# A change to a kernel

A Trainium2 kernel in Tile. Each change is traced through the code before it is run; then its result is given, and at the end why.

## The inputs

From the reference program:

~~~python
D_MODEL = 2048
BATCH = 1
SEQ = 256
DEPTH = 2
GRID_W = 64
CTX_LEN = 256
N_EVEN = (DEPTH + 1) // 2
N_ODD = DEPTH // 2
CONV_W = 3 * D_MODEL // 4
CONV_K = 31
SSM_W = D_MODEL // 4
SSM_P = 16
SSM_G = SSM_W // SSM_P
SSM_N = 64
EVEN_IN = 2 * CONV_W + SSM_W
EVEN_MIX = CONV_W + SSM_W
SGU_W = D_MODEL
SGU_CHUNK = 128
SGU_HEADS = 8
SGU_HD = SGU_W // SGU_HEADS
D_FF = 2 * D_MODEL
RMS_EPS = 1e-6
LN_EPS = 1e-5
kernel_name = 'hybrid_conv_s5_sgu_dit_block'
_first_inputs = setup_inputs
_narrow_inputs = setup_inputs
~~~

The reference program's inputs, by name, type and shape:

~~~text
x: float32 [1, 256, 2048]
c: float32 [1, 2048]
ctx: float32 [1, 256, 2048]
c_ctx: float32 [2048]
ada_w: float32 [2, 2048, 12288]
ada_b: float32 [2, 12288]
norm_g: float32 [2, 2, 2048]
final_g: float32 [2048]
e_w_in: float32 [1, 2048, 3584]
e_conv_w: float32 [1, 31, 1536]
e_conv_b: float32 [1, 1536]
e_ln_g: float32 [1, 1536]
e_ln_b: float32 [1, 1536]
s5_a_re: float32 [1, 2, 32, 64]
s5_a_im: float32 [1, 2, 32, 64]
s5_log_step: float32 [1, 2, 32]
s5_b_re: float32 [1, 2, 32, 64, 16]
s5_b_im: float32 [1, 2, 32, 64, 16]
s5_c_re: float32 [1, 2, 32, 16, 64]
s5_c_im: float32 [1, 2, 32, 16, 64]
s5_d: float32 [1, 512]
s5_glu_w: float32 [1, 512, 512]
s5_glu_b: float32 [1, 512]
e_w_out: float32 [1, 2048, 2048]
o_w_in: float32 [1, 2048, 4096]
o_ln_g: float32 [1, 2048]
o_ln_b: float32 [1, 2048]
o_sgu_w: float32 [1, 8, 128, 128]
o_sgu_b: float32 [1, 8, 128]
o_w_out: float32 [1, 2048, 2048]
f_w_in: float32 [2, 2048, 8192]
f_conv_w: float32 [2, 3, 3, 8192]
f_conv_b: float32 [2, 8192]
f_w_out: float32 [2, 4096, 2048]
~~~

## The kernel

This version passes the check below. Parts that the changes do not touch are left out, as marked.

~~~python
from contextlib import ExitStack
import numpy as np
import concourse.bass as bass
import concourse.tile as tile
from concourse import mybir
F32 = mybir.dt.float32
F32R = mybir.dt.float32r
I32 = mybir.dt.int32
AF = mybir.ActivationFunctionType
OP = mybir.AluOpType
PSUM = bass.MemoryType.PSUM
D = 2048
KT = D // 128
CW = 1536
CT = CW // 128
MAGIC = 12582912.0
AHEAD = 250
RAW = 4
EARLY = 4
RAWS = 2
NT = 2
AH0 = (0, 100, 50)
CH = ((0, 4), (4, 4), (8, 4), (12, 4))
ORDER = (6, 4, 5)
RC = {0: 3.0, 6: 2.5, 4: 2.5, 5: 2.5}
RS = {4: 2.0, 5: 2.0, 7: 0.4, 8: 2.2}
LD = 160
NB = LD // 2
PE1 = 3
PE2 = 1000000000
PE3 = 4
PE0 = 4
PE4 = 1000000000
ADA_G = 0
PE5 = 2
AHEAD2 = 200
HOLD = 5
HP1 = 30
HP2 = 100
HP3 = 100
HP4 = 1000
PF = 0.62
PO = 0.0
ADA_E = {6: 2.0, 4: 1.2, 5: 1.2}
ADA_C = 0.6
ADA_EO = 1.6
ADA_F0 = [((0.3, 0.48), (0.0, 0.44)), (0.0, 1.0)]
ADA_B = (0, 4, 0)
ADA_O1 = (0.0, 0.8)
ADA_O2 = (0.0, 0.7)
ADA_F1 = [((0.0, 0.54), (0.0, 0.5)), (0.0, 0.0)]
TWO_PI = 6.283185307179586
class Builder:
    def __init__(self, tc, A, out, ctx):
        self.tc, self.nc, self.A, self.out, self.ctx = tc, tc.nc, A, out, ctx
        e = ctx.enter_context
        self.cp = e(tc.tile_pool(name="cp", bufs=1))
        self.wp = e(tc.tile_pool(name="wp", bufs=1))
        self.xp = e(tc.tile_pool(name="xp", bufs=1))
        self.sp = e(tc.tile_pool(name="sp", bufs=2))
        self.dp = e(tc.tile_pool(name="dp", bufs=2, space=bass.MemoryType.DRAM))
        self.pp = e(tc.tile_pool(name="pp", bufs=1, space=PSUM))
        self.bg = []
        self.credit = 0.0
        self.pq = []
        self.cv = []
        self.ccredit = 0.0
        self.split_n = 0
        self.pool_every = 4
        self.ahead = AHEAD
    def const(self, name, shape, src=None, dtype=F32, eng=None):
        t = self.cp.tile(shape, dtype, name=name)
        if src is not None:
            (eng or self.nc.scalar).dma_start(t, src)
        return t
    def small(self, name, shape, dtype=F32, bufs=2):
        return self.sp.tile(shape, dtype, name=name, tag=name, bufs=bufs)
    def tmp(self, name, shape, dtype=F32):
        return self.tmpp.tile(shape, dtype, name=name, tag=name)
    def mm_bank(self):
        return self.pp.tile([128, 512], F32, name="mm", tag="mm", bufs=4)
    def tp_bank(self):
        return self.pp.tile([128, 512], F32, name="tp", tag="tp", bufs=2)
    def ms_bank(self):
        return self.pp.tile([128, 512], F32, name="ms", tag="ms", bufs=1)
    def ad_bank(self):
        return self.pp.tile([128, 512], F32, name="ad", tag="ad", bufs=1)
    def later(self, fns, cost):
        self.bg += [(cost, f) for f in fns]
    def pump(self, budget):
        self.credit = min(self.credit, 0.0) + budget
        while self.bg and self.credit > 0:
            c, f = self.bg.pop(0)
            self.credit -= c
            f()
    def cpump(self, budget):
        self.ccredit = min(self.ccredit, 0.0) + budget
        while self.cv and self.ccredit > 0:
            c, f = self.cv.pop(0)
            self.ccredit -= c
            f()
    def drain(self):
        while self.bg:
            self.bg.pop(0)[1]()
        self.credit = 0.0
    def split(self, hi, lo, raw):
        nc = self.nc
        nc.scalar.activation(hi, raw, AF.Copy)
        self.split_n += 1
        eng = nc.gpsimd if self.split_n % self.pool_every == 0 else nc.vector
        eng.tensor_sub(lo, raw, hi.bitcast(F32))
    def mm3(self, ps, xh, xl, wh, wl, first, last):
        nc = self.nc
        nc.tensor.matmul(ps, xh, wh, start=first, stop=False)
        nc.tensor.matmul(ps, xh, wl, start=False, stop=False)
        nc.tensor.matmul(ps, xl, wh, start=False, stop=last)
    def groups(self, wap, gs, toks, qs, ada=(0.0, 0.0), rate=None, crate=0.0, width=2, order=None, hold=0,
               hfs=(0, 1)):
        nc = self.nc
        ps = {g: [self.mm_bank() for _ in range(width)] for g in gs}
        steps = len(qs) * len(gs) * len(hfs)
        c0, c1 = 1024 * hfs[0], 1024 * hfs[-1] + 1024
        done = 0
        if order is None:
            order = [(qi, g) for qi in range(len(qs)) for g in gs]
        for qi, g in order:
            q, k0 = qs[qi]
            tq = toks[q] if isinstance(toks, dict) else toks
            if True:
                raw = self.wp.tile([128, 2048], F32, name="raw", tag="raw", bufs=RAW)
                with self.tc.high_priority(self.ahead):
                    nc.sync.dma_start(raw[:, c0:c1], wap[g, q, :, c0:c1])
                for hf in hfs:
                    hi = self.wp.tile([128, 2, 512], F32R, name="hi", tag="hi", bufs=3)
                    lo = self.wp.tile([128, 2, 512], F32R, name="lo", tag="lo", bufs=3)
                    with self.tc.high_priority(self.ahead):
                        self.split(hi.rearrange("p a n -> p (a n)"), lo.rearrange("p a n -> p (a n)"),
                                   raw[:, hf * 1024:(hf + 1) * 1024])
                    for i, (xh, xl, tsl) in enumerate(tq):
                        for a in range(2):
                            kt = k0 + hf * 2 + a
                            self.mm3(ps[g][i], xh[:, kt, tsl], xl[:, kt, tsl], hi[:, a], lo[:, a],
                                     qi == 0 and hf == hfs[0] and a == 0,
                                     qi == len(qs) - 1 and hf == hfs[-1] and a == 1)
                    done += 1
                    if self.pq:
                        self.pq.pop(0)()
                    self.pump(rate if rate is not None else
                              sum(c for c, _ in self.bg) / (steps - done + 1))
                    self.cpump(crate)
                    for k in range(2):
                        if done <= steps - hold:
                            self.ada_pump(0.5 * ada[k], k)
        return ps
    def ada_setup(self, pe, dve):
        self.ada_q = [[i for lv in pe for i in self.ada_items(*lv)], [i for lv in dve for i in self.ada_items_v(*lv)]]
        self.ada_v = dve
        self.ada_credit = [0.0, 0.0]
        self.ada_T = {}
        self.ada_row = {}
    def ada_items(self, l, v):
        nc = self.nc
        st = {}
        def slab(kt):
            def f():
                if kt == 0:
                    st["ps"] = self.ad_bank()
                raw = self.wp.tile([128, 2048], F32, name="raw", tag="raw", bufs=RAW)
                nc.sync.dma_start(raw, self.A["ada_w"][l, v, kt])
                for j in range(4):
                    nc.tensor.matmul(st["ps"][32 * j:32 * j + 32, :], self.cst[:, kt],
                                     raw[:, 512 * j:512 * j + 512], start=kt == 0, stop=kt == KT - 1,
                                     tile_position=(0, 32 * j))
            return f
        def fin():
# ... lines 176 to 178 left out
            if v in (2, 5):
                self.gate_out(l, v, acc)
                return
            tp = self.tp_bank()
            for b in range(4):
                nc.tensor.transpose(tp[:, 128 * b:128 * b + 128], acc[:, 128 * b:128 * b + 128], self.ident)
            t = self.cp.tile([128, 2, 16], F32, name=f"adaT{l}{v}")
# ... lines 186 to 190 left out
    def ada_items_v(self, l, v):
        nc = self.nc
        st = {}
        def open_():
            acc = st["acc"] = self.yp.tile([128, D], F32, name="adacc", tag="adacc", bufs=1)
            nc.gpsimd.memset(acc, 0.0)
            nc.sync.dma_start(acc[0:1], self.A["ada_r"][l, v])
        def slab(i):
            kt, c = i // 2, slice(1024 * (i % 2), 1024 * (i % 2) + 1024)
            def f():
                if i == 0:
                    open_()
                raw = self.yp.tile([128, 1024], F32, name="rawa", tag="rawa", bufs=2)
                nc.sync.dma_start(raw, self.A["ada_w"][l, v, kt, :, c])
                a = st["acc"][:, c]
                nc.vector.scalar_tensor_tensor(a, raw, self.cst[:, kt, 0:1], a, op0=OP.mult, op1=OP.add)
            return f
        def fin():
            acc = st["acc"]
            ps = self.ms_bank()
            for j in range(4):
                nc.tensor.matmul(ps[32 * j:32 * j + 32, :], self.ones[:, :32], acc[:, 512 * j:512 * j + 512],
# ... lines 213 to 215 left out
            if v in (2, 5):
                self.gate_out(l, v, x)
                return
            tp = self.tp_bank()
            for b in range(4):
                nc.tensor.transpose(tp[:, 128 * b:128 * b + 128], x[:, 128 * b:128 * b + 128], self.ident)
            t = self.cp.tile([128, 1, 16], F32, name=f"adaT{l}{v}")
# ... lines 223 to 226 left out
    def ada_pump(self, n, k=0):
        q = self.ada_q[k]
        self.ada_credit[k] = min(self.ada_credit[k] + n, max(n, 4.0))
        while q and self.ada_credit[k] >= q[0][0]:
            c, f = q[0]
            q.pop(0)
            f()
            self.ada_credit[k] -= c
    def ada_until(self, table, key):
        q = self.ada_q[key in self.ada_v]
        while key not in table:
            q.pop(0)[1]()
    def gate_out(self, l, v, x):
        d = self.ada_row[l, v] = self.dp.tile([4, 512], F32, name="rowd", tag="rowd")
        self.nc.sync.dma_start(d, x[0:128:32])
    def gate_row(self, l, v):
        self.ada_until(self.ada_row, (l, v))
        row = self.hp.tile([128, D], F32, name="grow", tag="grow")
        for j in range(4):
            self.nc.sync.dma_start(row[:, 512 * j:512 * j + 512],
                                   self.ada_row[l, v][j:j + 1].to_broadcast([128, 512]))
        return row
    def mod_vecs(self, l, which, s=0):
        self.ada_until(self.ada_T, (l, 3 * which))
        self.ada_until(self.ada_T, (l, 3 * which + 1))
        sh, sc = self.ada_T[l, 3 * which], self.ada_T[l, 3 * which + 1]
        gs = self.small("gs", [128, 16])
        self.nc.vector.scalar_tensor_tensor(gs, sc[:, s], 1.0, self.ng[:, l, which], op0=OP.add, op1=OP.mult)
        return gs, sh[:, s]
    def rsqrt(self, v, w, tag, pool=None):
        nc = self.nc
        pool = pool or self.sp
        def tl(n, dtype=F32):
            return pool.tile([128, w], dtype, name=tag + n, tag=tag + n)
# ... lines 261 to 268 left out
            nc.vector.tensor_mul(t, y, y)
            nc.vector.scalar_tensor_tensor(t, t, -0.5, v, op0=OP.mult, op1=OP.mult)
            nc.vector.scalar_tensor_tensor(r, t, 1.5, y, op0=OP.add, op1=OP.mult)
            y = r
        return r
    def ssq_rms(self, ssq, n, tag):
        V = self.nc.vector
        T, parts = ssq.shape[1], ssq.shape[2]
        s, v, h, i, j, a, r = (self.small(tag + c, [128, T], I32 if c in "ij" else F32) for c in "svhijar")
        V.reduce_sum(s, ssq[:, :, :parts - 1], axis=mybir.AxisListType.X)
        V.tensor_scalar(s, s, n * 1e-6, None, op0=OP.add)
        col = [slice(t, t + 1) for t in range(T)]
        for c, t in zip(col, range(T)):
            V.tensor_scalar(v[:, c], ssq[:, t, parts - 1:], s[:, c], 1.0 / n, op0=OP.add, op1=OP.mult)
        for c in col:
            V.tensor_scalar(i[:, c], v[:, c].bitcast(I32), 1, None, op0=OP.logical_shift_right)
        for c in col:
            V.tensor_scalar(h[:, c], v[:, c], -0.5, None, op0=OP.mult)
        for c in col:
            V.tensor_scalar(j[:, c], i[:, c], -1.0, float(0x5F3759DF), op0=OP.mult, op1=OP.add)
        y = j.bitcast(F32)
        for _ in range(3):
            for c in col:
                V.scalar_tensor_tensor(a[:, c], y[:, c], h[:, c], y[:, c], op0=OP.mult, op1=OP.mult)
            for c in col:
                V.scalar_tensor_tensor(r[:, c], a[:, c], 1.5, y[:, c], op0=OP.add, op1=OP.mult)
            y = r
        return r
    def square_sum(self, src, acc):
        j = self.small("junk", [128, 512], mybir.dt.bfloat16, bufs=1)
        self.nc.scalar.activation(j, src, AF.Square, accum_out=acc)
    def norm_mod(self, h, ssq, l, which, xh, xl):
        nc = self.nc
        gs, sh = self.mod_vecs(l, which)
        with self.tc.high_priority(HP2):
            r = self.ssq_rms(ssq, D, "rn")
        for kc in range(4):
            k = slice(4 * kc, 4 * kc + 4)
            with self.tc.high_priority(HP3 if kc < 1 else HP4):
                self.norm_chunk(4 * kc, 4, [h[:, 0], h[:, 1]], r, gs[:, k], sh[:, k], xh[:, k], xl[:, k])
    def norm_chunk(self, k0, nk, rows, r, gs, sh, xh, xl):
        nc = self.nc
        xr = []
        for t in range(2):
            x = self.small("wk", [128, 512], bufs=4)[:, :128 * nk]
            src = rows[t][:, 128 * k0:128 * (k0 + nk)]
            if t:
                nc.scalar.activation(x, src, AF.Copy, scale=r[:, t:t + 1])
            else:
                nc.vector.tensor_scalar(x, src, r[:, t:t + 1], None, op0=OP.mult)
            xr.append(x)
        for b2 in range(nk // 2):
            tp = self.transposed(xr, 2 * b2)
            for a in range(2):
                kt = b2 * 2 + a
                self.mod_split(xh[:, kt], xl[:, kt], tp[:, a * 256:a * 256 + 256], gs, sh, kt)
    def transposed(self, z, b):
        tp = self.tp_bank()
        for a in range(2):
            for t in range(2):
                c0 = (b + a) * 128
                self.nc.tensor.transpose(tp[:, a * 256 + t * 128:a * 256 + t * 128 + 128], z[t][:, c0:c0 + 128],
                                         self.ident)
        return tp
    def mod_split(self, xh, xl, src, gs, sh, kt):
        nc = self.nc
        nc.scalar.activation(xh, src, AF.Identity, scale=gs[:, kt:kt + 1], bias=sh[:, kt:kt + 1])
        m = self.small("modr", [128, 256])
        if kt % 2:
            nc.scalar.activation(m, src, AF.Identity, scale=gs[:, kt:kt + 1], bias=sh[:, kt:kt + 1])
        else:
            nc.vector.tensor_scalar(m, src, gs[:, kt:kt + 1], sh[:, kt:kt + 1], op0=OP.mult, op1=OP.add)
        nc.vector.tensor_sub(xl, m, xh.bitcast(F32))
    def residual(self, h, ps, g, row, ssq, fg=None):
        nc = self.nc
        c = slice(512 * g, 512 * g + 512)
        for t in range(2):
            m = self.small("wk", [128, 512], bufs=4)
            nc.vector.tensor_mul(m, ps[t], row[:, c])
            nc.vector.tensor_add(h[:, t, c], h[:, t, c], m)
            if ssq is not None:
                self.square_sum(h[:, t, c], ssq[:, t, g:g + 1])
            if fg is not None:
                nc.vector.tensor_mul(h[:, t, c], h[:, t, c], fg[g])
    def out_proj(self, wap, h, row, ah, al, qs, ssq, ada, rate=None, lag=False, fg=None):
        toks = [(ah, al, slice(0, 128)), (ah, al, slice(128, 256))]
        n = len(qs)
        plan = [([0, 1], [(q, g) for g in (0, 1) for q in range(n - 1)] + [(n - 1, 0), (n - 1, 1)])] if lag else \
            [([g], None) for g in (0, 1)]
        for gs, order in plan + [([2], None), ([3], None)]:
            ps = self.groups(wap, gs, toks, qs, ada, rate, order=order, hold=HOLD if gs == [3] else 0)
            for g in gs:
                with self.tc.high_priority(HP1):
                    self.residual(h, ps[g], g, row, ssq, fg)
    def xpair(self):
        return (self.xp.tile([128, KT, 256], F32R, name="xh", tag="xh"),
                self.xp.tile([128, KT, 256], F32R, name="xl", tag="xl"))
    def setup(self):
        nc, A = self.nc, self.A
        self.cT = self.const("cT", [128, 2, 16], A["cT"], eng=nc.sync)
        self.ident = self.const("ident", [128, 128], A["ident"])
        self.ng = self.const("ng", [128, 2, 2, 16], A["norm_g"])
        self.ones = self.cp.tile([128, 128], F32, name="ones")
        nc.gpsimd.memset(self.ones, 1.0)
        sil = self.small("sil", [128, 2, 16], bufs=1)
        nc.scalar.activation(sil, self.cT, AF.Silu)
        self.cst = self.cp.tile([128, 16, 32], F32, name="cst")
        for s in range(2):
            nc.vector.tensor_copy(self.cst[:, :, 16 * s:16 * s + 16],
                                  sil[:, s, :, None].to_broadcast([128, 16, 16]))
        self.ada_setup([(0, 2), (0, 3), (0, 4), (0, 5)], [(1, 1), (1, 0), (1, 2), (1, 4), (1, 3), (1, 5)])
    def row_rms(self, rows, tag):
        ssq = self.small(tag, [128, 2, 4], bufs=1)
        for t in range(2):
            for g in range(4):
                self.square_sum(rows[t][:, 512 * g:512 * g + 512], ssq[:, t, g:g + 1])
        return self.ssq_rms(ssq, D, tag + "r")
    def ada0_items(self, k0, nk):
        nc = self.nc
        st = {}
        n, no = 128 * nk, 8 // nk
        def slab(s):
            def f():
                if s == 0:
                    st["ps"] = self.ad_bank()
                if s % 3:
                    raw = self.wp.tile([128, 2048], F32, name="raw", tag="raw", bufs=RAW)
                else:
                    raw = self.startp.tile([128, 2048], F32, name="raws", tag="raws", bufs=RAWS)
                nc.sync.dma_start(raw, self.A[f"ada0_w{nk}"][k0 // nk, s])
                for o in range(no):
                    for w in range(2):
                        j = 2 * w + o % 2
                        c = (w * no + o) * n
                        nc.tensor.matmul(st["ps"][32 * j:32 * j + 32, :n], self.cst[:, no * s + o],
                                         raw[:, c:c + n], start=s == 0 and o < 2,
                                         stop=s == 16 // no - 1 and o >= no - 2, tile_position=(0, 32 * j))
            return f
        def fin():
            kc, h = k0 // 4, k0 % 4
            acc = self.small("wk", [128, 512], bufs=4)
            nc.scalar.dma_start(acc[:, :n], self.A["ada0_b"][kc, :, 128 * h:128 * h + n])
            nc.vector.tensor_add(acc[:, :n], st["ps"][:, :n], acc[:, :n])
            tp = self.tp_bank()
            for b in range(nk):
                nc.tensor.transpose(tp[:, 128 * b:128 * b + 128], acc[:, 128 * b:128 * b + 128], self.ident)
            if h == 0:
                self.ada0 = (self.cp.tile([128, 2, 2, 4], F32, name=f"ada0T{kc}"),
                             self.cp.tile([128, 2, 4], F32, name=f"ada0g{kc}"))
            t, g = (x[..., h:h + nk] for x in self.ada0)
            src = tp[:, :n].rearrange("p (b w o s r) -> p o w s b r", b=nk, w=2, o=2, s=2, r=16)[:, :, :, :, :, 0]
            for w in range(2):
                nc.vector.tensor_copy(t[:, w], src[:, 0, w])
                nc.vector.tensor_add(t[:, w], t[:, w], src[:, 1, w])
            for s in range(2):
                nc.vector.scalar_tensor_tensor(g[:, s], t[:, 0, s], 1.0, self.ng[:, 0, 0, k0:k0 + nk],
                                               op0=OP.add, op1=OP.mult)
            self.mod0 = [(self.ada0[1][:, s], self.ada0[0][:, 1, s]) for s in range(2)]
        return [slab(k) for k in range(16 // no)] + [fin]
    def exp(self, x, out, tag):
        nc, v = self.nc, self.nc.vector
        w = x.shape[1]
        a = self.tmp(tag + "a", [128, w])
        k = self.tmp(tag + "k", [128, w])
        r = self.tmp(tag + "r", [128, w])
        p = self.tmp(tag + "p", [128, w])
        s = self.tmp(tag + "s", [128, w], I32)
        v.tensor_scalar(a, x, -87.0, 88.0, op0=OP.max, op1=OP.min)
        v.tensor_scalar(k, a, 1.4426950408889634, MAGIC, op0=OP.mult, op1=OP.add)
        v.tensor_scalar(k, k, MAGIC, None, op0=OP.subtract)
        v.scalar_tensor_tensor(r, k, -0.693359375, a, op0=OP.mult, op1=OP.add)
        v.scalar_tensor_tensor(r, k, 2.12194440e-4, r, op0=OP.mult, op1=OP.add)
        co = [1.0 / 5040, 1.0 / 720, 1.0 / 120, 1.0 / 24, 1.0 / 6, 0.5, 1.0]
        v.tensor_scalar(p, r, co[0], None, op0=OP.mult)
        for c in co[1:]:
            v.scalar_tensor_tensor(p, p, c, r, op0=OP.add, op1=OP.mult)
        v.tensor_scalar(s, k, 127.0, 8388608.0, op0=OP.add, op1=OP.mult)
        v.scalar_tensor_tensor(out, p, 1.0, s.bitcast(F32), op0=OP.add, op1=OP.mult)
    def s5_discretize(self):
        nc, A = self.nc, self.A
        v = nc.vector
        par = self.tmp("s5par", [128, 3, 32])
        nc.gpsimd.dma_start(par, A["s5_par"])
        self.s5T = {}
        self.iota = self.const("iota", [128, 128], A["iota"], eng=nc.gpsimd)
        q = self.cp.tile([128, 8, 32], F32, name="s5q")
        abr, abi, fr, fi, m4, u = (q[:, i] for i in range(6))
        self.s5 = dict(abr=abr, abi=abi, fr=fr, fi=fi, m4=m4, u=u)
        are, aim, ls = par[:, 0], par[:, 1], par[:, 2]
        dt = self.tmp("s5dt", [128, 32])
        self.exp(ls, dt, "ex")
        xa = self.tmp("s5xa", [128, 32])
        v.tensor_mul(xa, are, dt)
        mag = self.tmp("s5mag", [128, 32])
        self.exp(xa, mag, "ex")
        th = self.tmp("s5th", [128, 32])
        v.tensor_mul(th, aim, dt)
        k = self.tmp("s5k", [128, 32])
        v.tensor_scalar(k, th, 1.0 / TWO_PI, MAGIC, op0=OP.mult, op1=OP.add)
        v.tensor_scalar(k, k, MAGIC, None, op0=OP.subtract)
        hi = float(np.float32(6.28125))
        mid = float(np.float32(np.round((TWO_PI - hi) * 2.0 ** 21) / 2.0 ** 21))
        lo = float(np.float32(TWO_PI - hi - mid))
        for c in (hi, mid, lo):
            v.scalar_tensor_tensor(th, k, -c, th, op0=OP.mult, op1=OP.add)
        v.tensor_scalar(th, th, 3.1415925, -3.1415925, op0=OP.min, op1=OP.max)
        sn = self.tmp("s5sn", [128, 2, 32])
        nc.scalar.activation(sn[:, 0], th, AF.Sin)
        nc.scalar.activation(sn[:, 1], th, AF.Sin, scale=0.5)
        c1 = self.tmp("s5c1", [128, 32])
        v.tensor_mul(c1, sn[:, 1], sn[:, 1])
        v.tensor_scalar(c1, c1, -2.0, 1.0, op0=OP.mult, op1=OP.add)
        v.tensor_mul(abr, mag, c1)
        v.tensor_mul(abi, mag, sn[:, 0])
        nr = self.tmp("s5c1", [128, 32])
        v.tensor_scalar(nr, abr, 1.0, None, op0=OP.subtract)
        den = self.tmp("s5den", [128, 32])
        t = self.tmp("s5t", [128, 32])
        v.tensor_mul(den, are, are)
        v.tensor_mul(t, aim, aim)
        v.tensor_add(den, den, t)
# ... lines 490 to 505 left out
    def s5_powers(self):
        v = self.nc.vector
        pw = self.s5pw = self.cp.tile([128, 2, 8, 32], F32, name="s5pw")
# ... lines 509 to 522 left out
    def s5_set(self, p):
        c = self.s5c_
        return dict(bc=c.tile([128, 2, 2, 2, 4, 16], F32, name="bc_in", tag="bc_in"),
                    R=p.tile([128, 2, 2, 4, 5, 16], F32, name="RC", tag="RC"),
                    B=p.tile([128, 2, 2, 4, 4, 16], F32, name="BC", tag="BC"),
                    t=[c.tile([128, 4, 5, 16], F32, name=f"ct{i}", tag=f"ct{i}") for i in range(2)])
# ... lines 529 to 531 left out
        def load():
            st.update(self.s5_set(p))
            nc.gpsimd.dma_start(st["bc"], A["s5_bc"][T])
            for s in range(2):
                G.tensor_copy(st["B"][:, :, s, :, 0], st["bc"][:, 0, :, s])
            self.s5T[T] = (st["R"], st["B"])
        def cmul(key, d, part):
            def f():
                e0, n, k0, j = (0, 3, 1, 0) if key == "B" else (3, 5, 0, 1)
                us = slice(16 * d + 4 * T, 16 * d + 4 * T + 4)
                a = [self.s5pw[:, s, e0:e0 + n, us].rearrange("p e q -> p q e")[:, :, :, None]
                     .to_broadcast([128, 4, n, 16]) for s in range(2)]
                i = [st["bc"][:, j, d, s][:, :, None, :].to_broadcast([128, 4, n, 16]) for s in range(2)]
                o = st[key][:, d, part, :, k0:k0 + n]
                t1, t2 = (t[:, :, :n] for t in st["t"])
                G.tensor_mul(t1, i[part], a[0])
                G.tensor_mul(t2, i[1 - part], a[1])
                (G.tensor_add if part else G.tensor_sub)(o, t1, t2)
            return f
        return [load] + [cmul(k, d, s) for d in range(2) for k in "BR" for s in range(2)]
    def s5_input(self, u):
        for tt in range(4):
            self.nc.vector.transpose(out=self.X[:, :, 32 * tt:32 * tt + 32],
                                     in_=u[tt].rearrange("p (b n) -> p b n", n=32))
    def s5_static(self, sp):
        z = {}
        for d in range(2):
            z["R", d] = sp.tile([128, 2, 4, 5, 32], F32, name=f"R{d}")
            z["K", d] = sp.tile([128, 4, 4, 32], F32, name=f"K{d}")
        z["BA"] = sp.tile([128, 2, 4, 4, 32], F32, name="BA")
        for t in z.values():
            self.nc.gpsimd.memset(t, 0.0)
        self.s5z = z
    def s5_tables(self, T, d, t, k):
        nc, V = self.nc, self.nc.vector
        us = slice(d * 16 + 4 * T, d * 16 + 4 * T + 4)
        cs = self.csp.tile([128, 2, 4, 128], F32, name="cs", tag="cs", bufs=NT)
# ... lines 569 to 577 left out
    def s5_group(self, T, d, sp):
        nc, A = self.nc, self.A
        V, G = nc.vector, nc.gpsimd
# ... lines 581 to 583 left out
        R, K, BA = self.s5z["R", d], self.s5z["K", d], self.s5z["BA"]
        e0 = 3 if d == 0 else 0
        def tl(name, shape, dtype=F32):
            return sp.tile(shape, dtype, name=name, tag=name)
        fs = []
        def tables():
            st["cs"] = self.s5cs.pop((T, d), None)
            if st["cs"] is None:
                st["cs"] = self.s5_tables(T, d, tl("ta", [128, 4, 128]), tl("tb", [128, 4, 128]))
        def expand():
            while self.pq:
                self.pq.pop(0)()
            RC, BC = self.s5T[T]
# ... lines 597 to 606 left out
        def gt():
            st["G"] = tl("G", [128, 2, 4, 128])
            for s in range(2):
                tp = self.ms_bank()
                for q in range(4):
                    nc.tensor.transpose(tp[:, 128 * q:128 * q + 128],
                                        BA[:, s, q].rearrange("p i c -> p (i c)"), self.ident)
                nc.scalar.activation(st["G"][:, s].rearrange("p q n -> p (q n)"), tp, AF.Copy)
        fs.append((0.0, gt))
        def kf():
            ps = self.ms_bank()
            pv = ps.rearrange("p (q i c) -> p q i c", q=4, i=4)
            for q in range(4):
# ... lines 620 to 637 left out
        def smm():
            st["S"] = []
            for s in range(2):
                tp = self.tp_bank()
                for q in range(4):
                    nc.tensor.matmul(tp[:, 128 * q:128 * q + 128], st["G"][:, s, q], self.X[:, 4 * T + q],
                                     start=True, stop=True)
                st["S"].append(tp)
        fs.append((0.0, smm))
        def order(ap):
            a = ap.rearrange("p q (z c) -> p q z c", z=2)
            return a if d == 0 else a[:, :, :, ::-1]
        def rot():
            c, s_ = st["cs"][:, 0], st["cs"][:, 1]
            Sr, Si = (order(x.rearrange("p (q c) -> p q c", q=4)) for x in st["S"])
            v4 = lambda x: x.rearrange("p q (z c) -> p q z c", z=2)
            ta, tb = (tl(n, [128, 4, 128]) for n in ("ta", "tb"))
            w = st["w"] = tl("w", [128, 2, 4, 128])
            V.tensor_mul(v4(ta), Si, v4(s_))
            V.tensor_mul(v4(w[:, 0]), Sr, v4(c))
            V.tensor_mul(v4(tb), Sr, v4(s_))
            V.tensor_mul(v4(w[:, 1]), Si, v4(c))
            V.tensor_add(w[:, 0], w[:, 0], ta)
            V.tensor_sub(w[:, 1], w[:, 1], tb)
        fs.append((3.6, rot))
        def scan(s):
            def f():
                for q in range(4):
                    o = st["w"][:, s, q]
                    a = s5["m4"][:, d * 16 + 4 * T + q:d * 16 + 4 * T + q + 1].to_broadcast([128, 128])
                    V.tensor_tensor_scan(o, a, o, 0.0, op0=OP.mult, op1=OP.add)
            return f
        fs += [(0.8, scan(s)) for s in range(2)]
        def unrot():
            H = st["H"] = tl("H", [128, 2, 4, 64])
# ... lines 673 to 685 left out
        def ymm():
            ps = self.ms_bank()
            w = 1 if d == 0 else 0
            for q in range(4):
# ... lines 690 to 703 left out
    def s5_gelu(self, T):
        nc = self.nc
        def f():
            if T == 0:
                self.yT = self.s5c_.tile([128, 2, 2, 4, 5, 16], F32, name="RC", tag="RC")
                self.yT = self.yT.rearrange("p a b c d e -> p (a b c d e)")[:, :1024].rearrange("p (T n) -> p T n", T=4)
            t = self.small("modr", [128, 256])
            nc.vector.transpose(out=t.rearrange("p (h q c) -> p q h c", h=2, c=32),
                                in_=self.yall[:, 4 * T:4 * T + 4].rearrange("p q (h n) -> p q h n", h=2))
            tp = self.tp_bank()
            for h in range(2):
                nc.tensor.transpose(tp[:, 128 * h:128 * h + 128], t[:, 128 * h:128 * h + 128], self.ident)
            nc.scalar.activation(self.yT[:, T].rearrange("p (h n i) -> p h n i", h=2, i=4),
                                 tp[:, :256].rearrange("p (h i n) -> p h n i", h=2, i=4), AF.Gelu_apprx_tanh)
        return f
    def s5_output(self, mh, ml):
        nc = self.nc
        y = self.yT
        gw = self.wp.tile([128, 2048], F32, name="raw", tag="raw", bufs=RAW).rearrange("p (k n) -> p k n", k=4)
        nc.sync.dma_start(gw, self.A["glu_w"])
        for m in range(4):
            ps = (self.ms_bank, self.tp_bank)[m % 2]()
            for k in range(4):
                nc.tensor.matmul(ps[:, :256], gw[:, k, 128 * m:128 * m + 128], y[:, k], start=k == 0, stop=k == 3)
# ... lines 728 to 732 left out
    def conv_setup(self, p):
        nc, A = self.nc, self.A
        self.cvF = p.tile([128, 8, NB], F32, name="cvF")
        nc.scalar.dma_start(self.cvF, A["cv_f"])
        self.cvG = p.tile([NB, 2, 128], F32, name="cvG")
        nc.scalar.dma_start(self.cvG, A["cv_g"])
        self.cvT = p.tile([32, 3 * NB + 128], F32, name="cvT")
        nc.scalar.dma_start(self.cvT, A["cv_t"])
        self.z2 = p.tile([128, 2, CW], F32, name="z2")
        self.bst = p.tile([128, 2, 3, 6], F32, name="bst")
        self.cvp = p
    def conv31(self, m, z):
        nc = self.nc
        V = nc.vector
        st = {}
        c = slice(256 * m, 256 * m + 256)
        def taps():
            t = st["t"] = self.cvp.tile([32, 256], F32, name="cvt", tag="cvt")
            nc.scalar.dma_start(t, self.A["e_conv_w"][:, c])
            w = st["w"] = self.cvp.tile([NB, 3, 256], F32, name="cvw", tag="cvw", bufs=2)
            for k in (0, 1):
                n = 2 - k
                ps = self.tp_bank()
                for i in range(n):
                    nc.tensor.matmul(ps[:NB, 256 * i:256 * i + 256], self.cvT[:, NB * (2 * k + i):NB * (2 * k + i + 1)],
                                     t, start=True, stop=True)
                nc.scalar.activation(w[:, 2 * k:2 * k + n].rearrange("p a n -> p (a n)"), ps[:NB, :256 * n], AF.Copy)
        def fwd(b):
            def f():
                ps = st["f", b] = self.tp_bank()
                for part in range(2):
                    for t in range(2):
                        nc.tensor.matmul(ps[:NB, 256 * part:256 * part + 256], self.cvF[:, 4 * b + 2 * part + t],
                                         z[:, t], start=t == 0, stop=t == 1)
            return f
        def prod(b):
            def f():
                ps = st["f", b][:NB].rearrange("p (s n) -> p s n", s=2)
                p, q = (self.small("wk", [128, 512], bufs=4)[:NB].rearrange("p (s n) -> p s n", s=2) for _ in range(2))
                V.tensor_mul(p, ps, st["w"][:, 0, None].to_broadcast([NB, 2, 256]))
                V.tensor_mul(q, ps[:, ::-1], st["w"][:, 1:3])
                V.tensor_add(p, p, q)
                st["p", b] = p
            return f
        def inv():
            ps = self.ms_bank()
            for b in range(2):
                o = ps[:, 256 * b:256 * b + 256]
                for part in range(2):
                    nc.tensor.matmul(o, self.cvG[:, part], st["p", b][:, part], start=part == 0, stop=False)
                nc.tensor.matmul(o, self.cvT[:, 3 * NB:], st["t"], start=False, stop=True)
            nc.scalar.activation(self.z2[:, :, c], ps.rearrange("p (b n) -> p b n", b=2), AF.Copy)
            if m % 2:
                for t in range(2):
                    V.bn_stats(self.bst[:, t, m // 2], self.z2[:, t, 256 * m - 256:256 * m + 256])
        return [(0.0, taps), (0.0, fwd(0)), (0.0, fwd(1)), (2.2, prod(0)), (2.2, prod(1)), (0.8, inv)]
    def even(self):
        nc, A, tc = self.nc, self.A, self.tc
        right = lambda name: tc.tile_pool(name=name, bufs=1, side="right")
        self.setup()
        W, WO = A["e_w_in"], A["e_w_out"]
# ... lines 794 to 799 left out
        self.X = x_pool.__enter__().tile([128, 16, 128], F32, name="X")
# ... lines 801 to 805 left out
        rows2 = lambda: [cxp.tile([128, D], F32, name=f"row{t}", tag=f"row{t}") for t in range(2)]
# ... lines 807 to 809 left out
        acc = {g: [ap.tile([128, 512], F32, name=f"acc{g}{i}") for i in range(2)] for g in range(EARLY)}
# ... lines 811 to 822 left out
        def mod_x(k0, nk):
            k = slice(k0, k0 + nk)
            m = slice(k0 % 4, k0 % 4 + nk)
            self.norm_chunk(k0, nk, lat, rl, *(x[:, m] for x in self.mod0[0]), self.xh[:, k], self.xl[:, k])
            if k0 % 4 == 0:
                mod.append(self.mod0[1])
        def mod_c(kc):
            c = [ccp_.tile([128, 4, 256], F32R, name="cc" + n, tag="cc" + n, bufs=2) for n in "hl"]
            self.norm_chunk(4 * kc, 4, ctx, rc, *mod[kc], *c)
            return [(*c, h) for h in halves]
        self.pool_every = 10 ** 9
        mod_x(*CH[0])
        tt = [rp.tile([128, 4, 128], F32, name=n) for n in ("ta", "tb")]
# ... lines 836 to 841 left out
        def gate(m, pg):
            while self.cv:
                self.cpump(1.0)
            z = self.cvp.tile([128, 2, 256], F32, name="zg", tag="zg")
            for t in range(2):
                s = self.small("modr", [128, 256])
                nc.scalar.activation(s, pg[t][:, :256], AF.Sigmoid)
                nc.vector.tensor_mul(z[:, t], s, pg[t][:, 256:])
            self.cv += self.conv31(m, z)
        for ci, (k0, nk) in enumerate(CH):
# ... lines 852 to 857 left out
            if last:
# ... lines 859 to 862 left out
                zcp = tc.tile_pool(name="zcp", bufs=1)
# ... lines 864 to 927 left out
        while self.cv:
            self.cpump(2.0)
            self.pump(RS[7])
            self.ada_pump(ADA_C)
        mh, ml = self.mh, self.ml = self.xpair()
        for f in self.ln_items():
            f()
            self.pump(RS[7])
            self.ada_pump(ADA_C)
        zcp.__exit__(None, None, None)
        self.hp = self.ctx.enter_context(tc.tile_pool(name="hp", bufs=1))
        h = self.hp.tile([128, 2, D], F32, name="h")
        for t in range(2):
            nc.sync.dma_start(h[:, t], A["x"][t])
        row = self.gate_row(0, 2)
        self.pool_every = PE3
        self.out_proj(WO, h, row, mh, ml, q4[:3], None, (ADA_EO, 0.0), rate=RS[8])
        self.drain()
        sp.__exit__(None, None, None)
        self.ada_pump(ADA_G)
        self.s5_output(mh, ml)
        cs_pool.__exit__(None, None, None)
        x_pool.__exit__(None, None, None)
        s5d_pool.__exit__(None, None, None)
        self.s5c.__exit__(None, None, None)
        self.pool_every = PE4
        ssq = self.new_ssq()
        self.out_proj(WO, h, row, mh, ml, q4[3:], ssq, (ADA_EO, 0.0))
        return h, ssq
    def ln_items(self):
        nc = self.nc
        V = nc.vector
        st = {}
        def stats():
            mv = st["mv"] = self.small("lnmv", [128, 2, 2], bufs=1)
            for t in range(2):
                V.bn_aggr(mv[:, t], self.bst[:, t].rearrange("p g s -> p (g s)"))
            vv = self.small("ov", [128, 2], bufs=1)
            V.tensor_scalar(vv, mv[:, :, 1], 1e-5, None, op0=OP.add)
            st["r"] = self.rsqrt(vv, 2, "rn")
            st["b"] = self.small("lnb", [128, 1], bufs=1)
            V.scalar_tensor_tensor(st["b"], mv[:, 1, 0:1], -1.0, st["r"][:, 1:2], op0=OP.mult, op1=OP.mult)
        def norm(k):
            def f():
                c = slice(512 * k, 512 * k + 512)
                V.tensor_scalar(self.z2[:, 0, c], self.z2[:, 0, c], st["mv"][:, 0, 0:1], st["r"][:, 0:1],
                                op0=OP.subtract, op1=OP.mult)
                nc.scalar.activation(self.z2[:, 1, c], self.z2[:, 1, c], AF.Identity, scale=st["r"][:, 1:2],
                                     bias=st["b"])
            return f
        def apply(b):
            def f():
                tp = self.transposed([self.z2[:, t] for t in range(2)], 2 * b)
                s = self.small("wk", [128, 512], bufs=4).rearrange("p (a n) -> p a n", a=2)
                for a in range(2):
                    ct = 2 * b + a
                    nc.scalar.activation(s[:, a], tp[:, 256 * a:256 * a + 256], AF.Silu,
                                         scale=self.ecp[:, 0, ct:ct + 1], bias=self.ecp[:, 1, ct:ct + 1])
                hi = self.mh[:, 2 * b:2 * b + 2]
                nc.scalar.activation(hi, s, AF.Copy)
                V.tensor_sub(self.ml[:, 2 * b:2 * b + 2], s, hi.bitcast(F32))
            return f
        return [stats] + [f for k in range(3) for f in (norm(k), apply(2 * k), apply(2 * k + 1))]
    def odd(self, ah, al):
        nc, A = self.nc, self.A
        lat = [(self.xh, self.xl, slice(0, 128)), (self.xh, self.xl, slice(128, 256))]
        q4 = [(q, 4 * q) for q in range(4)]
        W = A["o_w_in"]
        with self.tc.tile_pool(name="op", bufs=1) as op:
            sw = op.tile([128, 8, 128], F32, name="sguw")
            nc.scalar.dma_start(sw, A["sgu_w"])
            sb = op.tile([128, 8], F32, name="sgub")
            nc.scalar.dma_start(sb, A["sgu_b"])
            v = op.tile([128, 2, D], F32, name="v")
            bst = op.tile([128, 2, 4, 6], F32, name="bst")
            both = self.groups(W, [4, 5], lat, q4, (PF * ADA_O1[0], PO * ADA_O1[1]))
            for g in range(4):
                if g > 1:
                    both = self.groups(W, [4 + g], lat, q4, ADA_O1)
                ps = both[4 + g]
                for t in range(2):
                    nc.scalar.activation(v[:, t, 512 * g:512 * g + 512], ps[t], AF.Gelu_apprx_tanh)
                    nc.vector.bn_stats(bst[:, t, g], v[:, t, 512 * g:512 * g + 512])
            mv = op.tile([128, 2, 2], F32, name="mv")
            for t in range(2):
                nc.vector.bn_aggr(mv[:, t], bst[:, t].rearrange("p g s -> p (g s)"))
            vv = self.small("ov", [128, 2], bufs=1)
            nc.vector.tensor_scalar(vv, mv[:, :, 1], 1e-5, None, op0=OP.add)
            r = self.rsqrt(vv, 2, "rn")
            rows = {}
            def norm(t, g):
                def f():
                    c = slice(512 * g, 512 * g + 512)
                    x = v[:, t, c]
                    if t == 0:
                        rows[g] = op.tile([128, 2, 512], F32, name="lnrow", tag="lnrow", bufs=1)
                        nc.sync.dma_start(rows[g], bass.AP(tensor=A["o_ln"].tensor,
                                                           offset=A["o_ln"].offset + 512 * g,
                                                           ap=[[0, 128], [D, 2], [1, 512]]))
                    nc.vector.tensor_scalar(x, x, mv[:, t, 0:1], r[:, t:t + 1], op0=OP.subtract, op1=OP.mult)
                    nc.vector.tensor_mul(x, x, rows[g][:, 0])
                    nc.vector.tensor_add(x, x, rows[g][:, 1])
                return f
            for g in range(4):
                for t in range(2):
                    self.bg.append((1.6, norm(t, g)))
            for g in range(4):
                ps = self.groups(W, [g], lat, q4, ADA_O1)[g]
                us = []
                for t in range(2):
                    s = self.ad_bank() if t else self.ms_bank()
                    for hh in range(2):
                        hd = 2 * g + hh
                        nc.tensor.matmul(s[:, 256 * hh:256 * hh + 256], sw[:, hd],
                                         v[:, t, 256 * hd:256 * hd + 256], start=True, stop=True)
                    u = self.small("wk", [128, 512], bufs=4)
                    nc.scalar.activation(u, ps[t], AF.Gelu_apprx_tanh)
                    for hh in range(2):
                        c = slice(256 * hh, 256 * hh + 256)
                        hd = 2 * g + hh
                        nc.vector.scalar_tensor_tensor(u[:, c], s[:, c], sb[:, hd:hd + 1], u[:, c],
                                                       op0=OP.add, op1=OP.mult)
                    us.append(u)
                def tr(g=g, us=us):
                    for b in range(2):
                        tp = self.tp_bank()
                        for a in range(2):
                            for t in range(2):
                                c0 = (2 * b + a) * 128
                                nc.tensor.transpose(tp[:, a * 256 + t * 128:a * 256 + t * 128 + 128],
                                                    us[t][:, c0:c0 + 128], self.ident)
                        kt = 4 * g + 2 * b
                        o = ah[:, kt:kt + 2].rearrange("p a n -> p (a n)")
                        nc.scalar.activation(o, tp, AF.Copy)
                        nc.vector.tensor_sub(al[:, kt:kt + 2].rearrange("p a n -> p (a n)"), tp, o.bitcast(F32))
                self.bg.append((1.2, tr))
            self.drain()
    def conv9(self, z, ct, dst):
        nc = self.nc
        st = {}
        fs = []
        c0 = (ct % 4) * 128
        def tr():
            tp = self.tp_bank()
            st["tp"] = tp
            for a in range(2):
                for t in range(2):
                    nc.tensor.transpose(tp[:, a * 256 + t * 128:a * 256 + t * 128 + 128],
                                        z[t][:, c0 + 128 * a:c0 + 128 * a + 128], self.ident)
            for a in range(2):
                nc.scalar.activation(dst[:, a], tp[:, 256 * a:256 * a + 256], AF.Identity,
                                     scale=self.fcw[:, ct + a, 4:5], bias=self.fcb[:, ct + a:ct + a + 1])
        fs.append(tr)
        def tap(dy, dx):
            def f():
                y0, y1 = max(0, -dy), 4 - max(0, dy)
                x0, x1 = max(0, -dx), 64 - max(0, dx)
                for a in range(2):
                    s = st["tp"][:, 256 * a:256 * a + 256].rearrange("p (y x) -> p y x", y=4)
                    o = dst[:, a].rearrange("p (y x) -> p y x", y=4)
                    w = self.fcw[:, ct + a, 3 * dy + dx + 4:3 * dy + dx + 5]
                    oo = o[:, y0:y1, x0:x1]
                    nc.vector.scalar_tensor_tensor(oo, s[:, y0 + dy:y1 + dy, x0 + dx:x1 + dx], w, oo,
                                                   op0=OP.mult, op1=OP.add)
            return f
        for dy in (-1, 0, 1):
            for dx in (-1, 0, 1):
                if dy or dx:
                    fs.append(tap(dy, dx))
        return fs
    def ffn(self, l, h, ssq, ada, ada_out):
        nc, A = self.nc, self.A
        lat = [(self.xh, self.xl, slice(0, 128)), (self.xh, self.xl, slice(128, 256))]
        q4 = [(q, 4 * q) for q in range(4)]
        W, WO = A["f_w_in"][l], A["f_w_out"][l]
        with self.tc.tile_pool(name=f"fp{l}", bufs=1) as fp:
            self.fcw = fp.tile([128, 64, 9], F32, name="fcw")
            nc.scalar.dma_start(self.fcw, A["f_conv_w"][l])
            self.fcb = fp.tile([128, 64], F32, name="fcb")
            nc.scalar.dma_start(self.fcb, A["f_conv_b"][l])
            row = fg = None
            both = self.groups(W, [0, 8], lat, q4, (PF * ada[0][0], 0.0))
            def half(g, gi):
                if g not in both:
                    both.update(self.groups(W, [g], lat, q4, ada[gi // 4] if g else (ada[0][0], 0.0)))
                z = []
                for t in range(2):
                    zt = fp.tile([128, 512], F32, name="z", tag="z", bufs=4)
                    nc.scalar.activation(zt, both[g][t], AF.Copy)
                    z.append(zt)
                return z
            for hh in range(2):
                ah = self.yp.tile([128, KT, 256], F32R, name="ah", tag="ah")
                al = self.yp.tile([128, KT, 256], F32R, name="al", tag="al")
                for i in range(4 * hh, 4 * hh + 4):
                    za = half(i, i)
                    ca = []
                    for b in range(2):
                        c = fp.tile([128, 2, 256], F32, name="ca", tag="ca", bufs=3)
                        ca.append(c)
                        self.later(self.conv9(za, 4 * i + 2 * b, c), 0.6)
                    zg = half(8 + i, i)
                    for b in range(2):
                        c = fp.tile([128, 2, 256], F32, name="cg", tag="cg", bufs=2)
                        self.later(self.conv9(zg, 32 + 4 * i + 2 * b, c), 0.6)
                        def fin(c=c, a=ca[b], kt=4 * (i - 4 * hh) + 2 * b, ah=ah, al=al):
                            nc.scalar.activation(c, c, AF.Silu)
                            nc.vector.tensor_mul(a, a, c)
                            nc.scalar.activation(ah[:, kt:kt + 2], a, AF.Copy)
                            nc.vector.tensor_sub(al[:, kt:kt + 2], a, ah[:, kt:kt + 2].bitcast(F32))
                        self.bg.append((1.2, fin))
                if row is None:
                    row = self.gate_row(l, 5)
                if hh == 1 and l == 1:
                    fg = [fp.tile([128, 512], F32, name="z", tag="z", bufs=4) for _ in range(4)]
                    for g in range(4):
                        nc.sync.dma_start(fg[g], bass.AP(tensor=A["final_g"].tensor,
                                                         offset=A["final_g"].offset + 512 * g,
                                                         ap=[[0, 128], [1, 512]]))
                qs = [(4 * hh + q, 4 * q) for q in range(4)]
                self.out_proj_tail(WO, h, row, ah, al, qs, ssq if hh == 1 else None, ada_out, fg)
    def out_proj_tail(self, wap, h, row, ah, al, qs, ssq, ada, fg):
        self.drain()
        self.out_proj(wap, h, row, ah, al, qs, ssq, ada, lag=True, fg=fg)
    def new_ssq(self):
        return self.small("ssq", [128, 2, 4])
    def program(self, stop=99):
# ... lines 1155 to 1159 left out
        self.yp = self.ctx.enter_context(self.tc.tile_pool(name="yp", bufs=1))
# ... lines 1161 to 1164 left out
        for l in range(2):
            if l == 1:
                self.xh, self.xl = self.xpair()
                self.ada_pump(ADA_B[1])
                self.norm_mod(h, ssq, 1, 0, self.xh, self.xl)
                ah = self.yp.tile([128, KT, 256], F32R, name="ah", tag="ah")
                al = self.yp.tile([128, KT, 256], F32R, name="al", tag="al")
                self.odd(ah, al)
                ssq = self.new_ssq()
                row = self.gate_row(1, 2)
                self.out_proj(A["o_w_out"], h, row, ah, al, q4, ssq, ADA_O2)
                if stop == 4:
                    return dict(h=h)
            self.xh, self.xl = self.xpair()
            self.ada_pump(ADA_B[2 * l])
            self.norm_mod(h, ssq, l, 1, self.xh, self.xl)
            ssq = self.new_ssq()
            self.ffn(l, h, ssq, *(ADA_F0 if l == 0 else ADA_F1))
            if stop == 3 + 2 * l:
                return dict(h=h)
# ... lines 1185 to 1194 left out
def tile_w(w):
    K, N = w.shape
    return w.reshape(K // 512, 4, 128, N // 512, 512).transpose(3, 0, 2, 1, 4).reshape(N // 512, K // 512, 128, 2048)
def chan(v):
    s = v.shape
    return np.moveaxis(v.reshape(*s[:-1], s[-1] // 128, 128), -1, 0)
def layout(i):
    i = {k: np.asarray(v) for k, v in i.items()}
    A = {}
# ... lines 1204 to 1239 left out
    def gn(v):
        return v.reshape(2, 16, 2, 64).transpose(2, 3, 0, 1).reshape(128, 32)
    ls = np.broadcast_to(i["s5_log_step"][0][:, :, None], (2, 32, 64))
    A["s5_par"] = np.stack([gn(i["s5_a_re"][0]), gn(i["s5_a_im"][0]), gn(ls)], 1)
    def state(v):
        return v.reshape(2, 4, 4, 2, 64, 16).transpose(1, 3, 4, 0, 2, 5).reshape(4, 128, 2, 4, 16)
# ... lines 1246 to 1248 left out
    A["s5_d"] = np.tile(i["s5_d"][0].reshape(16, 32).T, (4, 1))
# ... lines 1250 to 1263 left out
def kernel(**inputs):
    import concourse.bacc as bacc
    from concourse.bass_utils import run_bass_kernel_spmd
    arrays = layout(inputs)
    nc = bacc.Bacc("TRN2", target_bir_lowering=False, num_devices=1)
    A = {k: nc.dram_tensor(f"in_{k}", v.shape, mybir.dt.from_np(v.dtype), kind="ExternalInput").ap()
         for k, v in arrays.items()}
    out = nc.dram_tensor("out", (2, 128, D), F32, kind="ExternalOutput").ap()
    with tile.TileContext(nc) as tc, ExitStack() as ctx:
        Builder(tc, A, out, ctx).program()
    r = run_bass_kernel_spmd(nc, [{f"in_{k}": v for k, v in arrays.items()}], core_ids=[0])
    return r.results[0]["out"].reshape(1, 256, D)
~~~

## The check

Each version is built for the chip and then run in the instruction-level simulator with its race detector on. The run must end, and the outputs must be finite and agree with the reference within bounds. A version can fail by a data race, a semaphore race, a deadlock, NaN or inf, wrong values, a read of memory that it has not written, or a refusal by the build. The simulator fills memory that was never written with NaN and refuses most reads of bytes that still belong to an earlier tile. Tile gives a tile its slot at its first write; tiles of one tag take their slots in the order in which the code first writes them, while other ready work may be reordered; a deadlock over slots is found when the kernel is built.

## Change 1, to the kernel above

~~~diff
--- before.py
+++ after.py
@@ -44,11 +44,11 @@
 ADA_E = {6: 2.0, 4: 1.2, 5: 1.2}
 ADA_C = 0.6
 ADA_EO = 1.6
-ADA_F0 = [((0.3, 0.48), (0.0, 0.44)), (0.0, 1.0)]
-ADA_B = (0, 4, 0)
-ADA_O1 = (0.0, 0.8)
-ADA_O2 = (0.0, 0.7)
-ADA_F1 = [((0.0, 0.54), (0.0, 0.5)), (0.0, 0.0)]
+ADA_F0 = [((0.5, 0.1), (0.5, 0.1)), (0.75, 0.15)]
+ADA_B = (0, 0, 0)
+ADA_O1 = (1.1, 0.1)
+ADA_O2 = (1.3, 0.1)
+ADA_F1 = [((0.0, 0.2), (0.0, 0.2)), (0.0, 0.0)]
 TWO_PI = 6.283185307179586
 class Builder:
     def __init__(self, tc, A, out, ctx):
@@ -376,7 +376,7 @@
         for s in range(2):
             nc.vector.tensor_copy(self.cst[:, :, 16 * s:16 * s + 16],
                                   sil[:, s, :, None].to_broadcast([128, 16, 16]))
-        self.ada_setup([(0, 2), (0, 3), (0, 4), (0, 5)], [(1, 1), (1, 0), (1, 2), (1, 4), (1, 3), (1, 5)])
+        self.ada_setup([(0, 2), (0, 3), (0, 4), (0, 5), (1, 1), (1, 0), (1, 2), (1, 4), (1, 3)], [(1, 5)])
     def row_rms(self, rows, tag):
         ssq = self.small(tag, [128, 2, 4], bufs=1)
         for t in range(2):
@@ -1035,7 +1035,7 @@
                 ps = self.groups(W, [g], lat, q4, ADA_O1)[g]
                 us = []
                 for t in range(2):
-                    s = self.ad_bank() if t else self.ms_bank()
+                    s = self.tp_bank() if t else self.ms_bank()
                     for hh in range(2):
                         hd = 2 * g + hh
                         nc.tensor.matmul(s[:, 256 * hh:256 * hh + 256], sw[:, hd],
~~~

### Trace

1. The diff by hunk.
 - Constants: `ADA_F0`, `ADA_B`, `ADA_O1`, `ADA_O2`, `ADA_F1` change the credit rates of `ada_pump` for queue 0 (PE) and queue 1 (DVE).
 - `setup`: (1,1), (1,0), (1,2), (1,4), (1,3) move from `ada_items_v` to `ada_items`; only (1,5) stays on DVE. Touched: tags `raw`, `ad`, `wk`, `tp`, `rowd`, tiles `adaT1x`.
 - `odd`: the second token tile's `s` comes from tag `tp` (2 bufs) in place of `ad` (1 buf).

2. Do the constants keep their shape? `ffn` reads `ada[0][0]`, `ada[gi // 4]` with gi 0..7, and `ada_out`. `ADA_F0` unpacks to ((0.5,0.1),(0.5,0.1)) and (0.75,0.15); `ada[0][0]` is 0.5 and `ada[1]` is (0.5,0.1). `ADA_O1[0]` feeds `PF * ADA_O1[0]` = 0.682. `ADA_B` entries of 0 call `ada_pump(0)`, which only clamps the credit with `max(n, 4.0)`. All legal.

3. Can a consumer find its vector missing? `mod_vecs(1, 0)` calls `ada_until(self.ada_T, (1, 0))`, and `q = self.ada_q[key in self.ada_v]`. `ada_v` is now [(1,5)], so (1,0) selects queue 0, and popping goes through whatever is left of (1,1) and then (1,0). The next call for (1,1) finds it in the table. `gate_row(1, 2)` pops queue 0 up to the `fin` of (1,2). `mod_vecs(1, 1)` asks for (1,3), the last entry, after (1,4). `gate_row(1, 5)` selects queue 1. Each key is in the selected queue, so no pop on an empty list. Slow rates only move work into `ada_until`.

4. Are the results the same shape and value? `ada_items` makes `[128, 2, 16]` against `[128, 1, 16]`; `mod_vecs` indexes `sc[:, s]` with s = 0, legal in both. The weights are the same `self.A["ada_w"][l, v, kt]`, read whole as [128, 2048] rather than in two halves. The matmul contracts `self.cst[:, kt]`, where columns 0..15 are sample 0, with the slab and writes rows 32j..32j+31. `gate_out` takes `x[0:128:32]`, rows 0, 32, 64, 96, which are sample 0 for j = 0..3. The bias lines of `fin` (176 to 178) and the `adaT` copies (186 to 190) are left out, as is `layout`. Whether the bias has rows for l = 1 is not visible; `fin` serves any (l, v) by its closure, and this cannot be settled further.

5. Is the accumulation in the `ad` bank safe while it stays open over many steps? A slab issues four matmuls into quadrants 0..3 with `start=kt == 0`, `stop=kt == KT - 1`. The Trainium skill's PSUM page says a first matmul clears the bits of its bank in the quadrants it writes; here each j owns a quadrant, so j = 1 does not clear j = 0. At kt = 8 the flag is off and each quadrant adds. Between slabs no other tile may be in that bank while the `ad` tile lives. The four column tiles share row tile 0, so the row-tile collision does not arise.

6. Does another `ad` user fall between slabs? With one buffer, a second tile requested before the first tile's remaining slabs would wait on code that follows it. The old `odd` line, `self.ad_bank() if t else self.ms_bank()`, would be such a user: after (1,1) and (1,0), queue 0 runs in `odd` at 1.1 per step and may leave a later item, such as (1,4), half done at that point. The third hunk removes exactly that request. The remaining visible users are `ada0_items`, in the start-up phase, and the slabs of queue 0, which are strictly one item after another: slab 0..15, `fin`, next slab 0. The cycle cannot form from the printed lines.

7. Does `tp` with two buffers hold up in `odd`? At t = 1, two matmuls fill columns 0..255 and 256..511, and two `scalar_tensor_tensor` calls read them before the next trip; no pump lies between. One `tp` is live there. `tr` opens and consumes one at a time; `fin` opens one and consumes it. Each is complete in code before the next request, so at most one is held across a request. The vector instruction has one PSUM tensor, `s[:, c]`; `u` and `sb` are in SBUF. Bank count stays 4 + 2 + 1 + 1 = 8. Both matmuls use `start=True`; the second clears bits of the first half but not its data, and nothing accumulates there later.

8. In `ffn`, `conv9` keeps `st["tp"]` through its eight taps. A `fin` of (1,1) can fall between taps and asks for a second `tp`. `bg` runs in order, so only one `conv9` is open: 1 + 1 = 2 buffers. No stall without release.

9. Is `wk` (4 bufs) overrun by a `fin` in `odd`? Its `acc` line is hidden; the sister `ada0_items` uses `wk`. Suppose the same. `us` holds two until `tr(g)` runs in the next group. With 8 steps and cost 1.2: for the first `tr`, even a credit of about -1.2 becomes positive by step 6 (0.15+0.17+0.2+0.24+0.3+0.4 = 1.46). So `tr(g)` runs within group g+1, before the next `us`. Live: 2 + 1 = 3, below 4.

10. `raw` (4 bufs): a slab's tile is written by one DMA and read by four matmuls issued in the same call. Its only further need is the `ad` bank, whose preceding reader is an earlier `fin`. Every wait points back in code. Tile's own semaphores order the DMA with those matmuls.

11. `rowd` (2 bufs): order of use (0,2), (0,5), (1,2), (1,5), with (1,5) possibly ahead of (1,2). `gate_row(0, 2)` is read in `even`, where queue 1 gets 0.0; `gate_row(0, 5)` is called at the end of the first half of `ffn` 0. By then queue 1 has received 0.5 * 0.1 for roughly 64 steps, about 3 credits, for a list of 32 slabs plus `fin`; item costs are hidden, but completing it looks improbable. Later only (1,2) and (1,5) are live.

12. Space: five wider tiles at most, of which (1,2) makes none; four times 64 bytes is 256 bytes in `cp`. `adacc` and `rawa` remain. The total cannot be formed, and the growth is small.

13. Weighing: no printed line yields a failing order. The riskiest new access is the `ad` bank held open across `odd`; `s = self.tp_bank() if t else self.ms_bank()` closes it. The hidden bias lines and `cp` room leave some doubt. The forecast is a pass.

Verdict before the run: it passes the check (chance of passing: 86 in 100).

### Result

The version passed the check. It also gave the right result on a Trainium2 chip.

## Why change 1 passed

A near version deadlocked:

~~~text
DeadlockException: Deadlock detected!
Tile ad_10402 (needed by I-10403, InstMatmult from kernel.py::1041) is waiting for a slot of tag 'ad' (without tag= or offset=, a tile's tag is its name) of pool 'pp' (bufs=1); all of that tag's slots are held by ad_10087.
Tile tp_10727 (needed by I-10728, InstMatmult from kernel.py::1057) is waiting for a slot of tag 'tp' (without tag= or offset=, a tile's tag is its name) of pool 'pp' (bufs=2); all of that tag's slots are held by tp_10451, tp_10458.
[cut]
~~~

From that version to this one:

~~~diff
--- before.py
+++ after.py
@@ -1036,5 +1036,5 @@
                 us = []
                 for t in range(2):
-                    s = self.ad_bank() if t else self.ms_bank()
+                    s = self.tp_bank() if t else self.ms_bank()
                     for hh in range(2):
                         hd = 2 * g + hh
~~~

The place that could most easily have broken is tag `ad`, which has one buffer. A queue-0 item opens it at `if kt == 0: st["ps"] = self.ad_bank()`, and the bank is read only in `fin`, 16 slabs later. `ada_pump` spreads those slabs over the steps of `odd`, so an item such as (1,4) can be half done when the group's token loop runs.

With `s = self.ad_bank() if t else self.ms_bank()`, that loop asks for a second `ad` tile. It would need the first tile released, yet the remaining slabs and `fin` stand later in the code. Tiles of one tag are first written in code order. Later work can pass the waiting matmul, but it takes slots that it cannot give back, as `tp_10451` and `tp_10458` likely show, and the builder found that neither side could proceed.

The near version shows this: `ad_10402`, needed by I-10403, waits while `ad_10087` holds the tag. That `ad_10087` is an unfinished queue-0 accumulator is likely; the message does not name the item. The waiting `tp_10727` is likely stalled behind that.

With `self.tp_bank()`, `s` comes from two buffers, and each tile is filled and read within the same trip with no pump between. Slot order comes from the code and the stated builder rule. The chip run was also right.

The trace in hindsight. The forecast was right; step 6 decided it, and step 7 cleared the new bank.

Step 2, "which only clamps the credit": `ada_pump` also runs its `while`, and can pop if `ada_until` has left a cheaper head.

Step 6, "at 1.1 per step": `0.5 * ada[k]` gives 0.55, and 0.341 in the first pair of groups, at 0.682.

Step 11, "roughly 64 steps, about 3 credits": groups `[0, 8]` pass 0.0 for queue 1, so 48 steps give 2.4.

Steps 4, 9 and 11 rested on left-out bias lines, a supposed `acc` tag and hidden costs; the pass settles the bias and space doubts for this run.

To carry over. When work whose single-buffer PSUM accumulator stays open across pumped steps is moved into a phase, list every other request for that tag there, and check that none stands in the code between its first write and its last read.
